# A change to a kernel

A Trainium2 kernel in Tile. Each change is traced through the code before it is run; then its result is given, and at the end why.

## The inputs

From the reference program:

~~~python
D_MODEL = 1024
BATCH = 1
SEQ = 2048
DEPTH = 1
GRID_W = 64
CTX_LEN = 256
N_DIR = 2
CONV_W = 4
EPS = 1e-6
D_MIX = D_MODEL
D_FF = 4 * D_MODEL
GDN_HD = 64
GDN_WIDTH = 3 * D_MODEL // 8
GDN_HEADS = GDN_WIDTH // GDN_HD
GDN_CHUNK = 64
LRU_WIDTH = D_MODEL // 4
LRU_BLOCKS = 4
LRU_BW = LRU_WIDTH // LRU_BLOCKS
LRU_C = 8.0
RWKV_WIDTH = D_MIX - GDN_WIDTH - LRU_WIDTH
RWKV_HD = 64
RWKV_HEADS = RWKV_WIDTH // RWKV_HD
RWKV_DECAY_RANK = 64
RWKV_A_RANK = 64
RWKV_G_RANK = 128
RWKV_GN_EPS = 6.4e-4
RWKV_SIZES = (RWKV_WIDTH, RWKV_WIDTH, RWKV_WIDTH, N_DIR * RWKV_DECAY_RANK, N_DIR * RWKV_A_RANK, RWKV_G_RANK)
RWKV_IN = sum(RWKV_SIZES)
IN_SIZES = (3 * GDN_WIDTH, GDN_WIDTH, N_DIR * GDN_HEADS, N_DIR * GDN_HEADS, LRU_WIDTH, LRU_WIDTH, RWKV_IN)
D_IN = sum(IN_SIZES)
kernel_name = "hybrid_gdn_rglru_rwkv7_prefix_dit"
F32 = jnp.float32
_first_inputs = setup_inputs
_narrow_inputs = setup_inputs
~~~

The reference program's inputs, by name, type and shape:

~~~text
x: float32 [1, 2048, 1024]
c: float32 [1, 1024]
ctx: float32 [1, 256, 1024]
c_ctx: float32 [1024]
ada_w: float32 [1, 1024, 6144]
ada_b: float32 [1, 6144]
norm_mix_pre: float32 [1, 1024]
norm_mix_post: float32 [1, 1024]
norm_ffn_pre: float32 [1, 1024]
norm_ffn_post: float32 [1, 1024]
w_in: float32 [1, 1024, 3608]
gdn_conv: float32 [1, 4, 1152]
gdn_a_log: float32 [1, 2, 6]
gdn_dt_bias: float32 [1, 2, 6]
gdn_norm: float32 [1, 64]
lru_conv: float32 [1, 4, 256]
lru_conv_b: float32 [1, 256]
lru_wa: float32 [1, 2, 4, 64, 64]
lru_ba: float32 [1, 2, 256]
lru_wx: float32 [1, 2, 4, 64, 64]
lru_bx: float32 [1, 2, 256]
lru_lambda: float32 [1, 2, 256]
rwkv_mu: float32 [1, 1536]
rwkv_w0: float32 [1, 2, 384]
rwkv_w_up: float32 [1, 2, 64, 384]
rwkv_a0: float32 [1, 2, 384]
rwkv_a_up: float32 [1, 2, 64, 384]
rwkv_g_up: float32 [1, 128, 384]
rwkv_k_k: float32 [1, 384]
rwkv_k_a: float32 [1, 384]
rwkv_r_k: float32 [1, 6, 64]
rwkv_gn_w: float32 [1, 384]
rwkv_gn_b: float32 [1, 384]
w_out: float32 [1, 1024, 1024]
ffn_up: float32 [1, 1024, 4096]
ffn_down: float32 [1, 4096, 1024]
~~~

## The kernel

This version passes the check below. Parts that the changes do not touch are left out, as marked.

~~~python
from contextlib import ExitStack
from itertools import chain, zip_longest
import concourse.bass as bass
import concourse.tile as tile
from concourse import mybir
F32 = mybir.dt.float32
F32R = mybir.dt.float32r
I32 = mybir.dt.int32
AF = mybir.ActivationFunctionType
ALU = mybir.AluOpType
PSUM = bass.MemoryType.PSUM
DRAM = bass.MemoryType.DRAM
ADD, SUB, MUL = ALU.add, ALU.subtract, ALU.mult
# ... lines 14 to 17 left out
T = SEQ + CTX
NP = 9
# ... lines 20 to 24 left out
GW = 384
LW = 256
RW = 384
C_Z, C_BA, C_LX, C_LG, C_RW = 1152, 1536, 1560, 1816, 2072
NCH = T // 64
# ... lines 30 to 35 stand in the diff
    "ht": ([128, KD, HPAD], F32),
    "modc": ([128, 2, KD], F32),
    "gp2": ([128, D], F32),
    "kq": ([2, 128, NCH, 2, 3, 64], F32),
    "kv": ([2, 128, NCH, 2, 192], F32),
    "zs": ([128, 3, SEQ], F32),
    "ba": ([24, T], F32),
# ... lines 43 to 57 stand in the diff
}
class K:
    def __init__(self, tc, d, es):
        self.tc, self.nc, self.d = tc, tc.nc, d
        nc = self.nc
        self.V, self.A, self.G, self.PE, self.S = nc.vector, nc.scalar, nc.gpsimd, nc.tensor, nc.sync
        self.const = es.enter_context(tc.tile_pool(name="const", bufs=1))
# ... lines 65 to 68 left out
        self.ident = c.tile([128, 128], F32, name="ident")
        self.G.memset(self.ident, 0.0)
        self.G.affine_select(self.ident, self.ident, pattern=[[-1, 128]], compare_op=ALU.not_equal,
# ... lines 72 to 85 left out
    def act(self, out, in_, f, scale=1.0, bias=None, acc=None):
        kw = {}
# ... lines 88 to 107 left out
    def tt(self, e, out, a, b, op):
        return e.tensor_tensor(out=out, in0=a, in1=b, op=op)
    def ts(self, e, out, a, s1, op0, s2=None, op1=None):
# ... lines 111 to 113 left out
    def stt(self, out, a, s, b, op0, op1):
        return self.V.scalar_tensor_tensor(out=out, in0=a, scalar=s, in1=b, op0=op0, op1=op1)
    def rms(self, pool, ss, n, eps):
        V = self.V
# ... lines 118 to 124 left out
        for _ in range(4):
# ... lines 126 to 128 left out
    def mm(self, out, l, r, start=True, stop=True):
        self.last = self.PE.matmul(out, l, r, start=start, stop=stop).ins
    def params(self):
        d, S, tc = self.d, self.S, self.tc
# ... lines 133 to 137 left out
        with tc.tile_pool(name="par", bufs=1) as p, tc.tile_pool(name="parp", bufs=2, space=PSUM) as pp:
            for nm, rows in (("A", rowsA), ("B", rowsB)):
# ... lines 140 to 144 left out
                for k, r in rows:
                    src = d[k]
# ... lines 147 to 160 left out
def ada_first(k, pp, tag):
# ... lines 162 to 170 left out
    with k.tc.tile_pool(name="adaw", bufs=4, reuse_waits="tile") as p:
# ... lines 172 to 192 left out
ADA_W = 128
def ada_part(k, j, q, w):
    c0 = j * D + ADA_W * q
    src = k.d["ada_w"][0, :, c0:c0 + ADA_W].rearrange("(k p) f -> p k f", p=128)
    for a in range(2):
        k.G.dma_start(out=w[a], in_=src[:, 4 * a:4 * a + 4, :])
# ... lines 199 to 208 left out
    k.S.dma_start(out=out, in_=k.d["ada_b"][0:1, j * D + c0:j * D + c0 + ADA_W].to_broadcast([128, ADA_W]))
    k.S.dma_start(out=gr, in_=k.d[gain][0:1, c0:c0 + ADA_W].to_broadcast([128, ADA_W]))
# ... lines 211 to 234 left out
def make_h(k, w, pp, tag):
# ... lines 236 to 238 left out
    k.S.dma_start(out=d["ht"][:, :, 0:2], in_=zf[:, :, 0:2])
    k.S.dma_start(out=d["ht"][:, :, 258:261], in_=zf[:, :, 0:3])
    k.S.dma_start(out=d["ht"][:, :, 2309:2312], in_=zf[:, :, 0:3])
    def load(p):
        xt = []
        for i in range(2):
            t = w.tile([128, D], F32, name="mhx", bufs=2)
            src = d["ctx"][0, 128 * i:128 * i + 128, :] if p == 0 else \
                d["x"][0, 256 * (p - 1) + 128 * i:256 * (p - 1) + 128 * i + 128, :]
            k.S.dma_start(out=t, in_=src)
            xt.append(t)
        return xt
# ... lines 251 to 276 left out
    k.S.dma_start(out=raw, in_=src)
# ... lines 278 to 280 left out
class Proj:
    def __init__(self, k, es, tag, psb=2, u=4, hb=3, raw=4, side="right"):
# ... lines 283 to 315 left out
    def load(self, p):
        k = self.k
        out = []
        o = poff(p)
        for q in range(0, KD, self.u):
            raw, hh, hl = self.raw(F32), self.hp.tile([128, self.u, PW], F32R, name="hh"), self.raw(F32R)
            k.S.dma_start(out=raw, in_=k.d["ht"][:, q:q + self.u, o:o + PW])
            for a in range(0, self.u, 2):
                x = slice(a, a + 2)
                k.A.copy(hh[:, x, :], raw[:, x, :])
                k.tt(k.G, hl[:, x, :], raw[:, x, :], hh[:, x, :], SUB)
            out.append((hh, hl))
        return out
    def parts(self, f, h, a=0, b=PW):
        k = self.k
        ps = self.pp.tile([128, 512], F32, name="proj")
# ... lines 332 to 338 left out
    def products(self, ps, f, h, kk, a, b):
        hh, hl = h[kk // self.u]
        m = self.hi[f].shape[2]
        for n, (w, x) in enumerate(((self.hi[f], hh), (self.hi[f], hl), (self.lo[f], hh))):
            self.k.mm(ps[0:m, 0:b - a], w[:, kk, :], x[:, kk % self.u, a:b], kk == 0 and n == 0, kk == KD - 1 and n == 2)
    def feats(self, fs, h, a=0, b=PW):
        ps = [self.pp.tile([128, 512], F32, name="proj") for _ in fs]
        for kk in range(KD):
            for p, f in zip(ps, fs):
                self.products(p, f, h, kk, a, b)
        return ps
def drain(parts):
    while True:
# ... lines 352 to 356 left out
    k.act(out, ps, AF.Ln, scale=scale, bias=eps)
    k.act(out, out, AF.Exp, scale=-0.5)
def to_rows(k, pool, work, dst, src, tag):
    n = work.tile([128, 2, 2, 3, 64], F32, name="rows", tag=tag, bufs=1)
    for b in range(2):
        ps = pool.tile([128, 3, 2, 64], F32, name="nps", tag="sm")
        for pr in range(3):
            k.PE.transpose(ps[:, pr].rearrange("p a x -> p (a x)"), src[:, pr, 128 * b:128 * b + 128], k.ident)
        (k.A.copy if b == 0 else k.V.tensor_copy)(n[:, :, b], ps.rearrange("p r a x -> p a r x"))
# ... lines 366 to 374 stand in the diff
    c4 = lambda v: v.rearrange("p r (n t) -> p r n t", t=64)
    pj = Proj(k, es, "g", u=2, hb=5, raw=5)
    w = es.enter_context(tc.tile_pool(name="gfw", bufs=2, side="right"))
    gt = chain(gates(k), decays(k, sm))
    rest = ada_rest(k, es.enter_context(k.tc.tile_pool(name="adr", bufs=1, side="right")), sm, "sm")
    def rows(p, y, a):
        to_rows(k, sm, w, d["kv"][0, :, 4 * p:4 * p + 4, a, :], y, "gsq")
    def normed(p, y, sq, s):
        scale = 64.0 if s else 1.0
        k.table("natural_log_exp_and_others")
        for a, b in ((0, 2), (2, 3)):
            ps = sm.tile([128, 2, 256], F32, name="gssq", tag="sm")
            for j in range(a, b):
                k.mm(ps[:, j - a, :], k.ones2, sq[:, j, :])
# ... lines 389 to 391 left out
        k.tt(V, yk.rearrange("p c j t -> p j c t"), c4(y), c4(sq), MUL)
        yr = w.tile([128, 4, 3, 64], F32, name="gyr", bufs=1)
        V.tensor_copy(yr, yk[:, :, :, ::-1])
        for dd, v in enumerate((yk, yr)):
# ... lines 396 to 401 left out
    before = None
    tiles = lambda c: [(c + 128 * j, 128) for j in range(3)]
# ... lines 404 to 439 left out
        for _, p, h in pj.passes([[(C_LX + 128 * j, 128) for j in range(4)]]):
# ... lines 441 to 447 left out
def gdn_gates(k):
    N = 4
    with ExitStack() as es:
        pj = Proj(k, es, "z", psb=2)
        w = es.enter_context(k.tc.tile_pool(name="zfw", bufs=N, side="right"))
        wait = []
        for _, p, h in pj.passes([[(C_Z + 128 * j, 128) for j in range(3)]]):
            for j in range(3 if p else 0):
                ps = yield from pj.parts(j, h, 2, 258)
                x = w.tile([128, 256], F32, name="z")
                k.A.copy(x, ps[:, 0:256])
                wait.append((x, p, j))
                if len(wait) == N - 1 or p == NP - 1 and j == 2:
                    k.table("sigmoid_and_others")
                if k.tables == "sigmoid_and_others":
                    for x, p_, j_ in wait:
                        z = w.tile([128, 256], F32, name="zt", bufs=1)
                        k.act(z, x, AF.Tanh, scale=0.5)
                        k.stt(z, z, 1.0, x, ADD, MUL)
# ... lines 467 to 469 left out
def turns(*parts):
    for _ in zip_longest(*parts):
        yield
def rwkv_out(k, w, pp, tag):
    d, tc, V, A, G, pc = k.d, k.tc, k.V, k.A, k.G, k.pc
    for p in PIECES:
        t = slice(256 * p, 256 * p + 256)
# ... lines 477 to 484 stand in the diff
            ps = pp.tile([128, 2, 256], F32, name="rops", tag=tag)
            for j in range(a, b):
                k.mm(ps[:, j - a, :], k.ones2, y[:, :, j, :])
            for j in range(a, b):
                k.stt(c4(o)[:, j], c4(ps)[:, j - a], -1.0 / 64, y[:, :, j, :], MUL, ADD)
# ... lines 490 to 492 left out
        for a, b in ((0, 2), (2, 3)):
            ps = pp.tile([128, 2, 256], F32, name="rops", tag=tag)
            for j in range(a, b):
                k.mm(ps[:, j - a, :], k.ones2, o2[:, j, :])
# ... lines 497 to 500 left out
        k.S.dma_start(out=o, in_=d["bv"][:, :, t])
        k.tt(G, o2, o2, o, ADD)
        k.tt(G, o2, o2, rg, MUL)
        k.S.dma_start(out=d["ro"][:, :, t], in_=o2)
        yield
def gates(k):
    d, tc, V, A, G = k.d, k.tc, k.V, k.A, k.G
    es = ExitStack()
    p = es.enter_context(tc.tile_pool(name="gt", bufs=1, side="right"))
    def col(name, dd):
        t = p.tile([54, 1], F32, name=f"{name}{dd}")
        k.S.dma_start(out=t, in_=d[name][0, dd, :].rearrange("(h o) -> h o", o=1).unsqueeze(1).to_broadcast([6, 9, 1]))
# ... lines 513 to 518 left out
        k.S.dma_start(out=d["gb"][a, dd].rearrange("h (n t) -> (h n) t", t=256), in_=x)
    msk = p.tile([54, 16, 16], F32, name="msk")
    G.memset(msk, 1.0)
    for dd in range(2):
        b = p.tile([54, 256], F32, name="b", tag=("gsps", "c")[dd])
        k.S.dma_start(out=b, in_=d["ba"][6 * dd:6 * dd + 6, :].rearrange("h (n t) -> (h n) t", t=256))
# ... lines 525 to 528 left out
    for dd in range(2):
# ... lines 530 to 533 left out
        k.S.dma_start(out=x, in_=d["ba"][12 + 6 * dd:18 + 6 * dd, :].rearrange("h (n t) -> (h n) t", t=256))
# ... lines 535 to 555 left out
        pre = p.tile([54, 4, 4], F32, name="pre")
# ... lines 557 to 575 left out
def decays(k, pp):
    d, V, G = k.d, k.V, k.G
    es = ExitStack()
    w = es.enter_context(k.tc.tile_pool(name="gd", bufs=1, side="right"))
    neg = w.tile([128, 64], F32, name="neg")
    rows = w.tile([64, 4, 2, 64], F32, name="rows")
    G.memset(neg, 0.0)
    for h in HALF:
        G.affine_select(neg[h], neg[h], pattern=[[1, 64]], compare_op=ALU.is_ge, fill=-1e30, base=0, channel_multiplier=-1)
    G.memset(rows, 0.0)
    gb = d["gb"][0:3].rearrange("a d h t -> (a d h) t")
    for p in range(NP):
        for par in range(2):
            o = 32 * (1 - par)
            src = gb[par::2, 256 * p:256 * p + 256].rearrange("x (c t) -> x c t", t=64)
            for q in range(2):
                k.S.dma_start(out=rows[o:o + 18, :, q, :], in_=src)
        ps = pp.tile([128, 4, 64], F32, name="gdps", tag="sm")
# ... lines 594 to 596 left out
        for par in range(2):
            V.tensor_copy(cols[HALF[par]], ps[HALF[par], :, 32 * par:32 * par + 18])
        k.S.dma_start(out=d["gc"][:, 4 * p:4 * p + 4], in_=cols)
        yield
        for dd in range(2):
            dm = w.tile([128, 3, 4, 64], F32, name="dm")
            for par in range(2):
                src = d["gb"][0, dd, par::2, 256 * p:256 * p + 256].rearrange("h (c t) -> h c t", t=64)
# ... lines 605 to 617 left out
RW_TILES = [9, 10, 11, 3, 4, 5, 6, 7, 8, 0, 1, 2]
def rwkv_sweep(k, pj, pss, beside):
    d, tc, V, A, G = k.d, k.tc, k.V, k.A, k.G
    pc = k.pc
    with ExitStack() as es:
        c1 = es.enter_context(tc.tile_pool(name="rc", bufs=1, reuse_waits="tile"))
        w = es.enter_context(tc.tile_pool(name="rw", bufs=1, reuse_waits="tile"))
        psn = es.enter_context(tc.tile_pool(name="rsn", bufs=2, space=PSUM))
# ... lines 626 to 644 left out
        for nm in ("rwkv_w_up", "rwkv_a_up", "rwkv_g_up"):
            up = c1.tile([128, RW], F32, name=nm)
            src = d[nm][0]
# ... lines 648 to 651 left out
        c4 = lambda t: t.rearrange("p a (n t) -> p a n t", t=64)
        def lerp(h, fs, outs):
            at = [RW_TILES.index(f) for f in fs]
            tiles = pj.feats(at, h, 1, 259) if fs[-1] == RW_TILES[-1] else (drain(pj.parts(t, h, 1, 259)) for t in at)
# ... lines 656 to 660 left out
        for i, p in enumerate(RW_ORDER):
# ... lines 662 to 670 left out
            if lat:
# ... lines 672 to 674 left out
                for j in range(3):
                    ps = pss.tile([128, 512], F32, name="rps")
                    k.mm(ps[:, 0:256], gup[:, 128 * j:128 * j + 128], x3[:, 2, :])
                    A.copy(g[:, j, :], ps[:, 0:256])
                k.S.dma_start(out=d["rg"][:, :, t0 - 256:t0], in_=g)
# ... lines 680 to 683 left out
            rn = w.tile([128, 3, 256], F32, name="rn", tag="e3")
# ... lines 685 to 688 left out
            for a, b in ((0, 2), (2, 3)):
                ps = pss.tile([128, 2, 256], F32, name="rps")
                for j in range(a, b):
                    k.mm(ps[:, j - a, :], k.ones2, rn[:, j, :])
                k.act(rn[:, a:b, :], ps[:, 0:b - a, :], AF.Ln, bias=1e-6)
            k.act(rn, rn, AF.Exp, scale=-0.5)
            for _ in range(2 if i == 0 else 1):
                next(beside, None)
            for j in range(3):
# ... lines 698 to 707 stand in the diff
                c = w.tile([128, 3, 256], F32, name="c")
                e3 = w.tile([128, 3, 256], F32, name="e3")
                lw = w.tile([128, 3, 256], F32, name="lw")
                ta = w.tile([128, 3, 256], F32, name="ta")
                hs = slice(64 * dd, 64 * dd + 64)
                for up, x, b, o in ((wup, x3[:, 0, :], hw0, lw), (aup, x3[:, 1, :], ha0, ta)):
                    for j in range(3):
                        ps = pss.tile([128, 512], F32, name="rps")
                        k.mm(ps[:, 0:256], up[hs, 128 * j:128 * j + 128], x[hs, :])
                        k.act(o[:, j, :], ps[:, 0:256], AF.Tanh, scale=0.5, bias=b[:, 3 * dd + j:3 * dd + j + 1])
                k.ts(V, lw, lw, -0.5 * E05, MUL, -0.5 * E05, ADD)
                m = fl(rst)[:, dd:dd + 768]
                f = (lambda t: t[:, ::-1]) if dd else (lambda t: t)
                V.tensor_tensor_scan(out=f(fl(c)), data0=f(m), data1=f(fl(lw)), initial=0.0, op0=MUL, op1=ADD)
                k.tt(G, lw, c, lw, SUB)
# ... lines 723 to 732 stand in the diff
                kd = w.tile([128, 3, 256], F32, name=f"kd{dd}")
# ... lines 734 to 748 stand in the diff
                k.tt(G, kds[0], kds[0], r, MUL)
                bv = w.tile([128, 3, 256], F32, name="bv", tag="g")
                for j in range(3):
                    ps = pss.tile([128, 512], F32, name="rps")
                    k.mm(ps[:, 0:256], ork[:, j, :], kds[0][:, j, :])
                    k.tt(V, bv[:, j, :], ps[:, 0:256], v[:, j, :], MUL)
                k.S.dma_start(out=d["bv"][:, :, t0 - 256:t0], in_=bv)
def front(k):
    with ExitStack() as es:
        pj = Proj(k, es, "r", psb=3, u=2, hb=6, raw=6, side="left")
        pss = es.enter_context(k.tc.tile_pool(name="rss", bufs=3, space=PSUM))
        parts = make_h(k, es.enter_context(k.tc.tile_pool(name="mh", bufs=1, side="right")), pss, "rps")
        next(parts)
        ada_first(k, pss, "rps")
        for _ in range(3):
            next(parts)
        pj.weights([(C_RW + 128 * f, 128) for f in RW_TILES])
        rwkv_sweep(k, pj, pss, parts)
def softplus(k, p, x, n, m, tag):
    V = k.V
    e = p.tile([n, m], F32, name=tag + "e")
    r = p.tile([n, m], F32, name=tag + "r")
    s2 = p.tile([n, m], F32, name=tag + "s")
# ... lines 772 to 784 left out
class Lru:
# ... lines 786 to 810 left out
        k.S.dma_start(out=k.d["gg"][:, j, 256 * p - 256:256 * p], in_=u)
    def run(self, es):
        k, w = self.k, self.w
        d, tc, V, A, G, pc = k.d, k.tc, k.V, k.A, k.G, k.pc
        toks = [(0, CTX)] + [(CTX + 512 * i, 512) for i in range(4)]
        c1 = es.enter_context(tc.tile_pool(name="lc", bufs=1, side="right"))
# ... lines 817 to 843 left out
        def scans(j, xc):
            hs = self.x[j][:, 0:SEQ]
            last, seen = [0.0, 0.0], set()
            for g in (slice(0, 2), slice(2, 3), slice(3, 4), slice(4, 5)):
                both = []
                k.table("sigmoid_and_others")
                for dd in range(2):
                    i4 = 2 * dd + j
                    r, iv, th = [c1.tile([128, 768], F32, name=f"{nm}{dd}") for nm in ("lr", "li", "lth")]
                    at, q = [], 0
# ... lines 854 to 881 left out
                for m in range(g.stop - g.start):
                    for dd, (r, iv, th, at, _) in enumerate(both):
                        f = (lambda v: v[:, ::-1]) if dd else (lambda v: v)
                        o, n, _, s = at[m]
                        l = slice(o - CTX, o - CTX + n)
                        first = o > 0 and o not in seen
# ... lines 888 to 913 left out
def chunk_of(dd, n):
    b, i = divmod(n, 4)
    return 4 * piece_of(dd, b) + (i if dd == 0 else 3 - i)
class Lanes:
    def __init__(self, k, es):
        self.k = k
        self.p = es.enter_context(k.tc.tile_pool(name="ln", bufs=1, side="right"))
    def invert(self, mu, y, n, psp, upper=False):
        k = self.k
        V, G, A = k.V, k.G, k.A
        q = [slice(32 * i, 32 * i + 32) for i in range(4)]
        fst, snd = (q[0], q[2]), (q[1], q[3])
        c0, c1 = slice(0, 32), slice(32, 64)
# ... lines 927 to 950 left out
        V.transpose(out=x.rearrange("p u i -> p i u"), in_=yl)
        yield True
        for part, cc in ((slice(0, 128), c1), (fst[0], c0), (fst[1], c0)):
            V.transpose(out=y[part, :, cc].rearrange("p u i -> p i u"), in_=sw(yl[part]))
        for u0 in range(0, n, 16):
            m = min(16, n - u0)
            pc = psp.tile([128, 16, 32], F32, name="lmc", tag="lm")
            for u in range(m):
                for f, s in zip(fst, snd):
                    k.mm(pc[s, u, :], mo[f, u0 + u, :], x[f, u0 + u, :])
            yield False
            c = self.p.tile([128, 16, 32], F32, name="lc")
            for s in snd:
                A.copy(c[s, 0:m, :], pc[s, 0:m, :])
            py = psp.tile([128, 16, 32], F32, name="lmy", tag="lm")
            for u in range(m):
                for f, s in zip(fst, snd):
                    k.mm(py[f, u, :], c[s, u, :], y[s, u0 + u, c1])
            for f in fst:
                A.copy(y[f, u0:u0 + m, c1], py[f, 0:m, :])
            yield False
class Rounds:
    def __init__(self, sizes):
        self.sizes, self.at, self.ends = sizes, [], []
        for q, m in enumerate(sizes):
            self.at += [(q, u) for u in range(m)]
# ... lines 977 to 994 stand in the diff
        if inv is None or held and taken < rounds.free(begun - 3):
            return False
        held = next(inv, None)
        if held is None:
            inv, made = None, begun
        return True
# ... lines 1001 to 1017 stand in the diff
        while made < rounds.need(n):
# ... lines 1019 to 1034 stand in the diff
            if inverse():
                yield
            if next(ahead, False):
                yield
    k.step = NCH
def gdn_mixer(k, es, ln):
    rounds = Rounds([24] + 6 * [32])
    d, tc, V, A, G = k.d, k.tc, k.V, k.A, k.G
    half = HALF
    c1 = es.enter_context(tc.tile_pool(name="gc1", bufs=1, side="right"))
    colt = c1.tile([128, NCH, 18], F32, name="colt")
    k.S.dma_start(out=colt, in_=d["gc"])
    mu = c1.tile([128, 32, 64], F32, name="mu")
    ys = [c1.tile([128, 32, 64], F32, name=f"y{i}") for i in range(2)]
    ld = es.enter_context(tc.tile_pool(name="gld", bufs=2, side="right"))
    w = es.enter_context(tc.tile_pool(name="gmw", bufs=3, side="right"))
    ch = es.enter_context(tc.tile_pool(name="gch", bufs=2, side="right"))
    psg = es.enter_context(tc.tile_pool(name="gpg", bufs=1, space=PSUM, side="right"))
    psl = es.enter_context(tc.tile_pool(name="gpl", bufs=1, space=PSUM, side="right"))
    psc = es.enter_context(tc.tile_pool(name="gpc", bufs=2, space=PSUM, side="right"))
    for t in (mu, *ys):
        G.memset(t, 0.0)
    ee, late = {}, {}
    def gram(dd, n):
        c = chunk_of(dd, n)
        kq = ld.tile([128, 3, 64], F32, name="kq")
        dm = ld.tile([128, 3, 64], F32, name="dm", bufs=3)
        k.S.dma_start(out=kq, in_=d["kq"][dd, :, c, 0])
        k.S.dma_start(out=dm, in_=d["dm"][dd, :, c])
        k.tt(G, dm, dm, colt[:, c, 12 + 3 * dd:15 + 3 * dd].unsqueeze(2).to_broadcast([128, 3, 64]), MUL)
        ps = psg.tile([128, 3, 64], F32, name="gg")
# ... lines 1066 to 1072 stand in the diff
        c = chunk_of(dd, n)
        sl = c % 2
        if n % 2 == 0:
            e = w.tile([128, 3, 128], F32, name="e")
            t = 128 * (c // 2)
            for par in range(2):
                src = d["gb"][3, dd, par::2, t:t + 128].unsqueeze(0).to_broadcast([64, 3, 128])
                k.S.dma_start(out=e[half[par]], in_=src)
            ee[dd] = e
        e = ee[dd][:, :, 64 * sl:64 * sl + 64]
        kq = ld.tile([128, 2, 3, 64], F32, name="kqe", bufs=4)
        qa = ld.tile([128, 2, 3, 64], F32, name="qa", bufs=4)
        kv = ld.tile([128, 2, 3, 64], F32, name="kv", bufs=4)
        kn, vn = kv[:, 0], kv[:, 1]
        dm = ld.tile([128, 3, 64], F32, name="dml", bufs=2)
        k.S.dma_start(out=kq, in_=d["kq"][dd, :, c])
        k.S.dma_start(out=dm, in_=d["dm"][dd, :, c])
        k.S.dma_start(out=kv, in_=d["kv"][dd, :, c].rearrange("p a (r x) -> p a r x", x=64))
        ps = psc.tile([128, 3, 64], F32, name="gps")
        for r in range(3):
            for par in range(2):
                k.mm(ps[half[1 - par], r, :], kq[half[par], 0, r, :], kq[half[par], 1, r, :])
        for par in range(2):
            h, o = half[par], half[1 - par]
            k.tt(V, qa[o, par], ps[o], dm[o], MUL)
            k.tt(G, qa[h, par], kq[h, 1], e[h], MUL)
        k.tt(G, kq[:, 0], kq[:, 0], e, MUL)
        for r in range(3):
            k.act(kn[:, r, :], kn[:, r, :], AF.Copy, scale=colt[:, c, 6 + 3 * dd + r:7 + 3 * dd + r])
        late[dd, n] = (kq, qa, vn, kn, e[:, :, 63:64])
    st = []
    for dd in range(2):
# ... lines 1105 to 1107 left out
    def step(dd, n):
        kq, qa, vn, kn, el = late.pop((dd, n))
        c = chunk_of(dd, n)
        s, s2 = st[dd], ch.tile([128, 2, 3, 64], F32, name=f"s{dd}")
        st[dd] = s2
        z = psc.tile([128, 3, 64], F32, name="gps")
        for r in range(3):
            for par in range(2):
                h, o = half[par], half[1 - par]
                k.mm(z[o, r, :], kq[h, 0, r, :], s[h, par, r, :])
        r_ = ch.tile([128, 3, 64], F32, name=f"r{dd}", bufs=1)
        k.tt(V, r_, vn, z, SUB)
        se = ch.tile([128, 3, 64], F32, name=f"se{dd}", bufs=1)
        for par in range(2):
            h = half[par]
            k.tt(G, se[h], s[h, par], el[h].to_broadcast([64, 3, 64]), MUL)
        yield
        v = psc.tile([128, 3, 64], F32, name="gps")
        for r in range(3):
            for o in half:
                q, u = rounds.lane(dd, n, r)
                k.mm(v[o, r, :], ys[q % 2][o, u, :], r_[o, r, :])
        bt = colt[:, c, 12 + 3 * dd:15 + 3 * dd].unsqueeze(2).to_broadcast([128, 3, 64])
        for par in range(2):
            o = half[1 - par]
            k.tt(V, s[o, par], v[o], bt[o], MUL)
        yield
        ds = psc.tile([128, 3, 64], F32, name="gps")
        for r in range(3):
            for par in range(2):
                h, o = half[par], half[1 - par]
                k.mm(ds[h, r, :], kn[o, r, :], s[o, par, r, :])
        for par in range(2):
            h = half[par]
            k.tt(V, s2[h, par], se[h], ds[h], ADD)
        yield
        if n >= 4:
            out = psl.tile([128, 3, 64], F32, name="gout", tag="lm")
            for r in range(3):
                for par in range(2):
                    k.mm(out[half[par], r, :], s[:, par, r, :], qa[:, par, r, :])
            os = ch.tile([128, 3, 64], F32, name=f"o{dd}")
# ... lines 1150 to 1163 stand in the diff
    G.memset(msk, 1.0)
    for eq in range(2):
# ... lines 1166 to 1270 stand in the diff
    for _ in main:
        owe += k.rate
        while owe >= 1.0:
            owe -= 1.0
# ... lines 1275 to 1288 stand in the diff
            rec = Lru(k, e2)
            yield from lru_features(k, rec)
            with ExitStack() as e3:
                run = rec.run(e3)
                yield next(run)
                first = OutWeights(k, range(6))
                yield from turns(run, chain(gdn_gates(k), first.load(e1)))
        k.rate = rate
        last = OutWeights(k, range(6, KD))
        yield from last.load(e1)
        yield from out_proj(k, e1, {**first.at, **last.at})
PIECES = [3, 4, 2, 5, 1, 6, 0, 7]
class OutWeights:
    def __init__(self, k, rows):
        self.k, self.rows, self.at = k, rows, {}
    def load(self, es):
        k = self.k
        w = es.enter_context(k.tc.tile_pool(name=f"wo{self.rows[0]}", bufs=1))
        for kk in self.rows:
            hi, lo = [w.tile([128, D], F32R, name=f"o{x}{kk}") for x in ("hi", "lo")]
            for c in (slice(a, a + 256) for a in range(0, D, 256)):
                split(k, (k.V, k.G)[kk % 2], k.d["w_out"][0, 128 * kk:128 * kk + 128, c],
                      w.tile([128, 256], F32, name="oraw"), hi[:, c], lo[:, c])
            self.at[kk] = hi, lo
            yield
def out_proj(k, es, wo):
    d, tc, V, A, G = k.d, k.tc, k.V, k.A, k.G
# ... lines 1316 to 1319 left out
    k.S.dma_start(out=mc, in_=d["modc"])
    gp = w.tile([128, D], F32, name="ogp")
    k.S.dma_start(out=gp, in_=d["gp2"])
# ... lines 1323 to 1335 left out
        for dd in range(2):
            k.S.dma_start(out=go[:, dd], in_=d["go"][dd, :, t.start // 64:t.stop // 64])
        for y, src in ((z, d["zs"]), (mx[:, 3:5, :], d["lo"]), (mx[:, 5:8, :], d["ro"])):
# ... lines 1339 to 1342 left out
        ps = pp.tile([128, 3, 128], F32, name="ops")
# ... lines 1344 to 1361 left out
        k.S.dma_start(out=x, in_=d["x"][0, t, :])
# ... lines 1363 to 1390 left out
        k.S.dma_start(out=d["x1"][t, :], in_=x)
# ... lines 1392 to 1412 left out
        k.S.dma_start(out=d["h2"][:, :, tokens(i)], in_=h)
# ... lines 1414 to 1433 left out
def ffn(k):
    d, tc, V, A, G = k.d, k.tc, k.V, k.A, k.G
    NF = DFF // 128
    RB, UB, DB = 3, 4, 5
    with ExitStack() as es:
        pool = lambda name, bufs, **kw: es.enter_context(tc.tile_pool(name=name, bufs=bufs, reuse_waits="tile", side="right", **kw))
# ... lines 1440 to 1502 left out
        for hf in range(2):
            pieces = PIECES[4 * hf:4 * hf + 4]
            accs = [c2.tile([128, D], F32, name=f"facc{tt}") for tt in range(8)]
            for f2 in range(NF // 2):
                if hf == 0 and 4 <= f2 < 4 + D // ADA_W:
                    gate(f2 - 4)
                acts, downs = zip(*[up(2 * f2 + fi, h) for fi in range(2)])
                end = f2 == NF // 2 - 1
                if end and hf == 0:
                    h = tokens(PIECES[4:8])
                for tt in range(8):
                    g, c = tt // 4, slice(128 * (tt % 4), 128 * (tt % 4) + 128)
                    for oh in range(2):
                        s = slice(512 * oh, 512 * oh + 512)
                        ps = pd.tile([128, 512], F32, name="fdn")
                        n = 0
                        for fi in range(2):
                            for a, b in ((0, 0), (0, 1), (1, 0)):
                                k.mm(ps, acts[fi][a][:, g, c], downs[fi][b][:, s], n == 0, n == 5)
                                n += 1
                        if f2 == 0:
                            V.tensor_copy(accs[tt][:, s], ps)
                        else:
                            k.tt(V, accs[tt][:, s], accs[tt][:, s], ps, ADD)
                    if end:
# ... lines 1528 to 1535 stand in the diff
        "lru_wx", "lru_bx", "lru_lambda", "rwkv_mu", "rwkv_w0", "rwkv_w_up", "rwkv_a0", "rwkv_a_up", "rwkv_g_up",
        "rwkv_k_k", "rwkv_k_a", "rwkv_r_k", "rwkv_gn_w", "rwkv_gn_b", "w_out", "ffn_up", "ffn_down"]
def kernel(**inputs):
    import numpy as _np
    import concourse.bacc as _bacc
# ... lines 1541 to 1548 left out
    with tile.TileContext(nc, schedule_with_timeline_sim=True) as tc, ExitStack() as es:
        dr = es.enter_context(tc.tile_pool(name="dr", bufs=1, space=DRAM))
# ... lines 1551 to 1555 left out
~~~

## The check

Each version is built for the chip and then run in the instruction-level simulator with its race detector on. The run must end, and the outputs must be finite and agree with the reference within bounds. A version can fail by a data race, a semaphore race, a deadlock, NaN or inf, wrong values, a read of memory that it has not written, or a refusal by the build. The simulator fills memory that was never written with NaN and refuses most reads of bytes that still belong to an earlier tile. Tile gives a tile its slot at its first write; tiles of one tag take their slots in the order in which the code first writes them, while other ready work may be reordered; a deadlock over slots is found when the kernel is built.

## Change 1, to the kernel above

~~~diff
--- before.py
+++ after.py
@@ -30,6 +30,9 @@
 HALF = (slice(0, 64), slice(64, 128))
 TABLED = (AF.Exp, AF.Ln, AF.Tanh, AF.Sigmoid, AF.Silu, AF.Sqrt)
 E05 = 0.6065306597126334
+def steps_of(dd, p):
+    b = p if dd == 0 or p == 0 else NP - p
+    return slice(4 * b, 4 * b + 4)
 def poff(p):
     return 0 if p == 0 else 259 + 256 * (p - 1)
 SCRATCH = {
@@ -43,15 +46,14 @@
     "gb": ([4, 2, 6, T], F32),
     "gc": ([128, NCH, 18], F32),
     "dm": ([2, 128, NCH, 3, 64], F32),
-    "pk": ([2, 128, NCH, 3, 4, 64], F32),
-    "we": ([2, 128, 3, NCH], F32),
-    "vr": ([2, 128, NCH, 2, 192], F32),
+    "pk": ([128, NCH, 2, 3, 4, 64], F32),
+    "vr": ([128, NCH, 2, 192], F32),
     "bv": ([128, 3, SEQ], F32),
     "rg": ([128, 3, SEQ], F32),
     "gg": ([128, 2, SEQ], F32),
     "lo": ([128, 2, SEQ], F32),
     "ro": ([128, 3, SEQ], F32),
-    "yo": ([2, 128, NCH - 4, 3, 64], F32),
+    "yo": ([128, 2, NCH - 4, 3, 64], F32),
     "go": ([2, 128, NCH - 4, 3, 64], F32),
     "x1": ([SEQ, D], F32),
     "h2": ([128, KD, SEQ], F32),
@@ -366,9 +368,14 @@
     for c in range(2):
         for par in range(2):
             k.S.dma_start(out=dst[HALF[1 - par], c::2, :], in_=n[HALF[c], par].rearrange("p b r x -> p b (r x)"))
-def backwards(k, rows):
-    to, src = [rows(i).rearrange("(a t) c x -> a t (c x)", t=64) for i in (1, 0)]
-    k.S.dma_start(out=to, in_=src[:, ::-1, :])
+def backwards(k, rows, turn=False):
+    if not turn:
+        to, src = [rows(i).rearrange("(a t) c x -> a t (c x)", t=64) for i in (1, 0)]
+        k.S.dma_start(out=to, in_=src[:, ::-1, :])
+        return
+    for c in range(4):
+        to, src = [rows(i)[:, j].rearrange("(a t) x -> a t x", t=64) for i, j in ((1, 3 - c), (0, c))]
+        k.S.dma_start(out=to, in_=src[:, ::-1, :])
 def gdn_features(k, es, sm):
     d, tc, V, A, G = k.d, k.tc, k.V, k.A, k.G
     cw = k.pc["gdn_conv"]
@@ -477,8 +484,8 @@
         y, o, rg = [w.tile([128, 3, 256], F32, name=f"ro{n}") for n in range(3)]
         y0, c4 = y, lambda v: v.rearrange("p r (c t) -> p r c t", t=64)
         y, y2 = [x.rearrange("p r t -> p (r t)").rearrange("p (c r t) -> p c r t", r=3, t=64) for x in (y, o)]
-        for x, src in ((y, d["yo"][0]), (y2, d["yo"][1])):
-            k.S.dma_start(out=x, in_=src[:, 4 * p:4 * p + 4])
+        for x, src in ((y, d["yo"][:, 0, 4 * p:4 * p + 4]), (y2, d["yo"][:, 1, 28 - 4 * p:32 - 4 * p][:, ::-1])):
+            k.S.dma_start(out=x.rearrange("p c r t -> p c (r t)"), in_=src.rearrange("p c r t -> p c (r t)"))
         k.S.dma_start(out=rg, in_=d["rg"][:, :, t])
         k.tt(G, y, y, y2, ADD)
         for a, b in ((0, 2), (2, 3)):
@@ -698,10 +705,9 @@
                 k.stt(kk[:, j, :], kx[:, j, :], pc["rwkv_k_k"][:, j:j + 1], rn[:, j, :], MUL, MUL)
             three(6, v)
             three(0, r)
-            vr = d["vr"][0, :, 4 * p:4 * p + 4]
-            to_rows(k, psn, w, vr[:, :, 0, :], v, "c")
-            k.S.dma_start(out=vr[:, :, 1, :], in_=vr[:, :, 0, :])
-            backwards(k, lambda i: d["vr"][i, :, 4 * p:4 * p + 4].rearrange("p c a x -> p c (a x)"))
+            vr = lambda dd: d["vr"][:, steps_of(dd, p), dd]
+            to_rows(k, psn, w, vr(0), v, "c")
+            backwards(k, vr, True)
             kds = []
             for dd in range(2):
                 pk = w.tile([128, 4, 3, 4, 64], F32, name="pk")
@@ -723,10 +729,8 @@
                 k.act(e3, c, AF.Exp, scale=-1.0)
                 k.act(lw, lw, AF.Exp)
                 k.act(c, c, AF.Exp)
-                we = w.tile([128, 3, 4], F32, name="we", bufs=2)
-                V.tensor_copy(we, c4(c)[:, :, :, 0 if dd else 63])
-                k.S.dma_start(out=d["we"][dd, :, :, 4 * p:4 * p + 4], in_=we)
-                rv = (lambda t: t[:, :, :, ::-1]) if dd else (lambda t: t)
+                rv = (lambda t: t[:, :, ::-1, ::-1]) if dd else (lambda t: t)
+                V.tensor_copy(k.wend[:, steps_of(dd, p), dd, :].rearrange("p n r -> p r n"), rv(c4(c))[:, :, :, 63])
                 at = lambda a: pk[:, :, :, a, :].rearrange("p n r t -> p r n t")
                 k.tt(V, at(0), rv(c4(kk)), rv(c4(lw)), MUL)
                 k.tt(V, at(3), rv(c4(r)), rv(c4(c)), MUL)
@@ -734,15 +738,13 @@
                 for j in range(3):
                     k.ts(V, kd[:, j, :], ta[:, j, :], ka5[:, j:j + 1], MUL, kb5[:, j:j + 1], ADD)
                 k.tt(G, kd, kd, kx, MUL)
-                k.tt(V, at(1), rv(c4(kd)), rv(c4(e3)), MUL)
+                k.tt(V, at(2), rv(c4(kd)), rv(c4(e3)), MUL)
                 for j in range(3):
                     k.stt(e3[:, j, :], kk[:, j, :], -0.5, e3[:, j, :], MUL, MUL)
                 for j in range(3):
-                    k.stt(pk[:, :, j, 2, :], rv(c4(ta))[:, j], 1.0, rv(c4(e3))[:, j], ADD, MUL)
-                k.S.dma_start(out=d["pk"][dd, HALF[1], 4 * p:4 * p + 4], in_=pk[HALF[1]])
-                for a, to in enumerate((0, 2, 1, 3)):
-                    k.S.dma_start(out=d["pk"][dd, HALF[0], 4 * p:4 * p + 4, :, to, :].rearrange("p n r t -> p (n r) t"),
-                                  in_=pk[HALF[0], :, :, a, :].rearrange("p n r t -> p (n r) t"))
+                    k.stt(pk[:, :, j, 1, :], rv(c4(ta))[:, j], 1.0, rv(c4(e3))[:, j], ADD, MUL)
+                k.S.dma_start(out=d["pk"][:, steps_of(dd, p), dd].rearrange("p n r a t -> p n (r a t)"),
+                              in_=pk.rearrange("p n r a t -> p n (r a t)"))
                 kds.append(kd)
             if lat:
                 k.tt(G, kds[0], kds[0], kds[1], ADD)
@@ -977,18 +979,18 @@
             self.ends.append(len(self.at))
     def lane(self, dd, n, r):
         return self.at[6 * n + 3 * dd + r]
-    def runs(self, dd, n):
+    def runs(self, first, n):
         r = 0
-        while r < 3:
-            q, u = self.lane(dd, n, r)
-            m = min(3 - r, self.sizes[q] - u)
+        while r < n:
+            q, u = self.at[first + r]
+            m = min(n - r, self.sizes[q] - u)
             yield q, slice(u, u + m), slice(r, r + m), u + m == self.sizes[q]
             r += m
     def need(self, n):
         return self.lane(1, n, 2)[0] + 1
     def free(self, q):
         return -(-self.ends[q] // 6) if q >= 0 else 0
-def chains(k, rounds, gram, load, lanes, step, lead):
+def chains(k, rounds, gram, load, lanes, step, lead, early):
     inv, begun, made, held, taken = None, 0, 0, False, 0
     def inverse():
         nonlocal inv, made, held
@@ -1001,17 +1003,16 @@
     def operands():
         nonlocal inv, begun, held
         for n in range(NCH):
-            for dd in range(2):
-                while 2 * n + dd >= 2 * taken + lead:
-                    yield False
-                for q in gram(dd, n):
-                    yield True
-                    if q is not None:
-                        while inv is not None:
-                            if not inverse():
-                                yield False
-                        inv, begun, held = lanes(q, rounds.sizes[q]), begun + 1, False
-                        inverse()
+            while n >= taken + lead:
+                yield False
+            for q in gram(n):
+                yield True
+                if q is not None:
+                    while inv is not None:
+                        if not inverse():
+                            yield False
+                    inv, begun, held = lanes(q, rounds.sizes[q]), begun + 1, False
+                    inverse()
     ahead = operands()
     loaded = 0
     for n in range(NCH):
@@ -1019,16 +1020,14 @@
             a, b = next(ahead, False), inverse()
             assert a or b
             yield
-        while loaded < min(n + 2, NCH) and loaded == 0:
-            for dd in range(2):
-                load(dd, loaded)
+        while loaded < min(n + early, NCH):
+            load(loaded)
             loaded += 1
         k.step = n
-        for m, _ in enumerate(zip(*[step(dd, n) for dd in range(2)])):
+        for m, _ in enumerate(step(n)):
             yield
             if m == 1 and loaded < NCH:
-                for dd in range(2):
-                    load(dd, loaded)
+                load(loaded)
                 loaded += 1
             if m == 3:
                 taken = n + 1
@@ -1066,7 +1065,7 @@
         for r in range(3):
             for par in range(2):
                 k.mm(ps[half[1 - par], r, :], kq[half[par], r, :], kq[half[par], r, :])
-        for q, u, r, end in rounds.runs(dd, n):
+        for q, u, r, end in rounds.runs(6 * n + 3 * dd, 3):
             k.stt(mu[:, u, :], ps[:, r, :], -1.0, dm[:, r, :], MUL, MUL)
             yield q if end else None
     def load(dd, n):
@@ -1150,14 +1149,17 @@
             A.copy(os[:, :, ::-1] if dd else os, out)
             k.S.dma_start(out=d["go"][dd, :, c - 4], in_=os)
         yield
-    return chains(k, rounds, gram, load, lambda q, m: ln.invert(mu, ys[q % 2], m, psl), step, 20)
+    def both(f):
+        return lambda n: [f(dd, n) for dd in range(2)]
+    return chains(k, rounds, lambda n: chain(*both(gram)(n)), both(load), lambda q, m: ln.invert(mu, ys[q % 2], m, psl),
+                  lambda n: zip(*both(step)(n)), 10, 1)
 def rwkv_mixer(k, es, ln, psg):
-    rounds = Rounds(9 * [24])
+    rounds = Rounds([24] + 6 * [32])
     d, tc, V, A, G = k.d, k.tc, k.V, k.A, k.G
     half = HALF
     c1 = es.enter_context(tc.tile_pool(name="rc1", bufs=1))
-    ld = es.enter_context(tc.tile_pool(name="rld", bufs=16))
-    ch = es.enter_context(tc.tile_pool(name="rch", bufs=2))
+    ld = es.enter_context(tc.tile_pool(name="rld", bufs=3))
+    ch = es.enter_context(tc.tile_pool(name="rch", bufs=1))
     psl = es.enter_context(tc.tile_pool(name="rpl", bufs=1, space=PSUM))
     psc = es.enter_context(tc.tile_pool(name="rpc", bufs=2, space=PSUM))
     msk = c1.tile([128, 2, 64], F32, name="msk")
@@ -1166,105 +1168,111 @@
         for h in half:
             G.affine_select(msk[h, eq, :], msk[h, eq, :], pattern=[[1, 64]], compare_op=ALU.is_ge,
                             fill=0.0, base=eq - 1, channel_multiplier=-1)
+    mask = lambda h, eq: msk[h, eq:eq + 1, :].to_broadcast([h.stop - h.start, 6, 64])
     mu = c1.tile([128, 32, 64], F32, name="mu")
     ys = [c1.tile([128, 32, 64], F32, name=f"y{i}") for i in range(2)]
     for t in (mu, *ys):
         G.memset(t, 0.0)
-    wend = c1.tile([128, 2, 3, NCH], F32, name="wend")
-    k.S.dma_start(out=wend, in_=d["we"].rearrange("d p r c -> p d r c"))
-    pre, late = {}, {}
-    def gram(dd, n):
-        c = chunk_of(dd, n)
-        am = ld.tile([128, 2, 3, 64], F32, name="am")
-        zl = ld.tile([128, 2, 3, 64], F32, name="zl")
-        pk = ld.tile([128, 3, 4, 64], F32, name="pk", bufs=2)
-        k.S.dma_start(out=pk, in_=d["pk"][dd, :, c])
-        ges = [psg.tile([128, 3, 128], F32, name=f"rg{par}", tag="sm") for par in range(2)]
-        for r in range(3):
-            for h, ge in zip(half, ges):
-                k.mm(ge[:, r, :], pk[h, r, 1:3, :].rearrange("p a t -> p (a t)"), pk[h, r, 0:4:3, :])
-        for par, ge in enumerate(ges):
+    all_ = slice(0, 128)
+    late, states = {}, {}
+    units = [(u, par) for u in range(6) for par in range(2)]
+    def gram(n):
+        pb = ld.tile([128, 6, 2, 64], F32, name="pb")
+        k.S.dma_start(out=pb.rearrange("p u a t -> p u (a t)"),
+                      in_=d["pk"][:, n, :, :, 0:2, :].rearrange("p e r a t -> p (e r) (a t)"))
+        ps = psg.tile([128, 6, 64], F32, name="rm", tag="sm")
+        for u, par in units:
+            h = half[par]
+            k.mm(ps[h, u, :], pb[h, u, 1, :], pb[h, u, 0, :])
+        for q, at, u, end in rounds.runs(6 * n, 6):
+            A.copy(mu[:, at, :], ps[:, u, :])
+            yield q if end else None
+    def values(n):
+        sv = ld.tile([128, 4, 6, 64], F32, name="sv")
+        to, vr = sv.rearrange("p a u x -> p a (u x)"), d["vr"][:, n].rearrange("p e x -> p (e x)")
+        k.S.dma_start(out=to[half[1], 0:2], in_=vr[half[1]].unsqueeze(1).to_broadcast([64, 2, 384]))
+        k.S.dma_start(out=to[half[0], 2], in_=vr[half[0]])
+        k.S.dma_start(out=to[half[1], 3], in_=vr[half[0]])
+        states[n] = sv
+    def load(n):
+        pk = ld.tile([128, 6, 4, 64], F32, name="pk")
+        k.S.dma_start(out=pk.rearrange("p u a t -> p (u a t)"), in_=d["pk"][:, n].rearrange("p e r a t -> p (e r a t)"))
+        values(n)
+        if n == 0:
+            for par in range(2):
+                G.memset(states[0][half[par], 2 * par], 0.0)
+        zl = ld.tile([128, 2, 6, 64], F32, name="zl")
+        am = ld.tile([128, 2, 2, 3, 64], F32, name="am")
+        ps = psg.tile([128, 6, 64], F32, name="rkp", tag="sm")
+        for u, par in units:
+            k.mm(ps[half[1 - par], u, :], pk[half[par], u, 2, :], pk[half[par], u, 0, :])
+        for par in range(2):
             h, o = half[par], half[1 - par]
             A.copy(zl[h, par], pk[h, :, 0, :])
-            k.tt(V, am[:, par], ge[:, :, 64:128], msk[:, 1:2, :].to_broadcast([128, 3, 64]), MUL)
-            k.tt(V, zl[o, par], ge[o, :, 0:64], msk[o, 0:1, :].to_broadcast([64, 3, 64]), MUL)
-        pre[dd, n] = (am, zl)
-        for q, u, r, end in rounds.runs(dd, n):
-            for h, ge in zip(half, ges):
-                A.copy(mu[h, u, :], ge[h, r, 0:64])
-            yield q if end else None
-    def values(dd, n):
-        return d["vr"][dd, :, chunk_of(dd, n)].rearrange("p a (r x) -> p a r x", x=64)
-    st = []
-    for dd in range(2):
-        s = ch.tile([128, 2, 3, 64], F32, name=f"s{dd}")
-        k.S.dma_start(out=s, in_=values(dd, 0))
-        for par in range(2):
-            G.memset(s[half[par], par], 0.0)
-        st.append(s)
-    def load(dd, n):
-        c = chunk_of(dd, n)
-        uv = ld.tile([128, 2, 3, 64], F32, name="uv", bufs=3)
-        k.S.dma_start(out=uv, in_=values(dd, n))
-        kbr = ld.tile([128, 3, 3, 64], F32, name="kbr", bufs=4)
-        k.S.dma_start(out=kbr, in_=d["pk"][dd, :, c, :, 1:4, :])
-        kw, rt = kbr[:, :, 0:2, :], kbr[:, :, 2, :]
-        kbn = ld.tile([128, 3, 128], F32, name="kbn", bufs=3)
-        k.tt(G, kw, kw, wend[:, dd, :, c:c + 1].unsqueeze(3).to_broadcast([128, 3, 2, 64]), MUL)
-        tp = psc.tile([128, 3, 128], F32, name="rps")
-        for r in range(3):
-            k.PE.transpose(tp[:, r, :], kw[:, r].rearrange("p a t -> p (a t)"), k.ident)
-        A.copy(kbn, tp)
-        late[dd, n] = (*pre.pop((dd, n)), kbn, uv, rt)
-    def step(dd, n):
-        am, zl, kbn, uv, rt = late.pop((dd, n))
-        c = chunk_of(dd, n)
-        s, s2 = st[dd], ch.tile([128, 2, 3, 64], F32, name=f"s{dd}")
-        st[dd] = s2
-        if n + 1 < NCH:
-            k.S.dma_start(out=s2, in_=values(dd, n + 1))
-        z = psc.tile([128, 3, 64], F32, name="rps")
-        for r in range(3):
-            for par in range(2):
-                k.mm(z[half[par], r, :], zl[:, par, r, :], s[:, par, r, :])
-        zz = ch.tile([128, 3, 64], F32, name=f"zz{dd}", bufs=1)
+            k.tt(V, zl[o, par], ps[o], mask(o, 0), MUL)
+        for dd in range(2):
+            ps = psg.tile([128, 2, 3, 64], F32, name="rbk", tag="sm")
+            for r in range(3):
+                for par in range(2):
+                    h, u = half[par], 3 * dd + r
+                    k.mm(ps[:, par, r, :], pk[h, u, 1:3, :].rearrange("p a t -> p (a t)"), pk[h, u, 3, :])
+            k.tt(V, am[:, dd].rearrange("p a r t -> p (a r) t"), ps.rearrange("p a r t -> p (a r) t"), mask(all_, 1), MUL)
+        kw = ld.tile([128, 6, 128], F32, name="kw", bufs=2)
+        k.tt(G, kw, pk[:, :, 1:3, :].rearrange("p u a t -> p u (a t)"),
+             k.wend[:, n].rearrange("p e r -> p (e r)").unsqueeze(2).to_broadcast([128, 6, 128]), MUL)
+        kbn = ld.tile([128, 6, 128], F32, name="kbn")
+        for dd in range(2):
+            tp = psg.tile([128, 3, 128], F32, name="rtp", tag="sm")
+            for r in range(3):
+                k.PE.transpose(tp[:, r, :], kw[:, 3 * dd + r, :], k.ident)
+            A.copy(kbn[:, 3 * dd:3 * dd + 3, :], tp)
+        late[n] = am, zl, kbn, pk
+    def step(n):
+        am, zl, kbn, pk = late.pop(n)
+        sv = states.pop(n)
+        z = psc.tile([128, 6, 64], F32, name="rps")
+        for u, par in units:
+            k.mm(z[half[par], u, :], zl[:, par, u, :], sv[:, 2 * par, u, :])
+        zz = ch.tile([128, 6, 64], F32, name="zz")
         V.tensor_copy(zz, z)
-        se = ch.tile([128, 3, 64], F32, name=f"se{dd}", bufs=1)
+        se = ch.tile([128, 6, 64], F32, name="se")
         for par in range(2):
             h = half[par]
-            k.tt(G, se[h], s[h, par], wend[h, dd, :, c:c + 1].to_broadcast([64, 3, 64]), MUL)
-        yield
-        u = psc.tile([128, 3, 64], F32, name="rps")
-        for r in range(3):
-            for h in half:
-                q, at = rounds.lane(dd, n, r)
-                k.mm(u[h, r, :], ys[q % 2][h, at, :], zz[h, r, :])
-        V.tensor_copy(uv[half[0], 0], u[half[0]])
-        A.copy(uv[half[1], 1], u[half[1]])
-        yield
-        ds = psc.tile([128, 3, 64], F32, name="rps")
-        for r in range(3):
+            k.tt(G, se[h], sv[h, 2 * par],
+                 k.wend[h, n].rearrange("p e r -> p (e r)").unsqueeze(2).to_broadcast([64, 6, 64]), MUL)
+        yield
+        for dd in range(2):
+            us = psc.tile([128, 2, 3, 64], F32, name="rps")
+            for r in range(3):
+                for par in range(2):
+                    h, u = half[par], 3 * dd + r
+                    q, at = rounds.at[6 * n + u]
+                    k.mm(us[half[0], par, r, :], ys[q % 2][h, at, :], zz[h, u, :])
+            (A.copy if dd else V.tensor_copy)(sv[half[0], 1::2, 3 * dd:3 * dd + 3, :], us[half[0]])
+        yield
+        if n + 1 < NCH:
+            ds = psc.tile([128, 6, 64], F32, name="rps")
+            for u, par in units:
+                h = half[par]
+                k.mm(ds[h, u, :], kbn[:, u, h], sv[:, 2 * par + 1, u, :])
             for par in range(2):
                 h = half[par]
-                k.mm(ds[h, r, :], kbn[:, r, h], uv[:, par, r, :])
-        for par in range(2):
-            h = half[par]
-            k.tt(V, s2[h, par], se[h], ds[h], ADD)
+                k.tt(V, states[n + 1][h, 2 * par], se[h], ds[h], ADD)
         yield
         if n >= 4:
-            out = psl.tile([128, 3, 64], F32, name="rout", tag="lm")
-            for r in range(3):
-                for par in range(2):
-                    h = half[par]
-                    k.mm(out[h, r, :], s[h, par, r, :], rt[h, r, :], r == 0, False)
-            for r in range(3):
-                for par in range(2):
-                    k.mm(out[half[par], r, :], uv[:, par, r, :], am[:, par, r, :], False, r == 2)
-            os = ch.tile([128, 3, 64], F32, name=f"o{dd}")
-            A.copy(os[:, :, ::-1] if dd else os, out)
-            k.S.dma_start(out=d["yo"][dd, :, c - 4], in_=os)
-        yield
-    return chains(k, rounds, gram, load, lambda q, m: ln.invert(mu, ys[q % 2], m, psl, True), step, 16)
+            out = psl.tile([128, 6, 64], F32, name="rout", tag="lm")
+            for u, par in units:
+                h = half[par]
+                k.mm(out[h, u, :], sv[h, 2 * par, u, :], pk[h, u, 3, :], u == 0, False)
+            for u, par in units:
+                dd, r = divmod(u, 3)
+                k.mm(out[half[par], u, :], sv[:, 2 * par + 1, u, :], am[:, dd, par, r, :], False, u == 5)
+            os = ch.tile([128, 2, 3, 64], F32, name="o", bufs=2)
+            A.copy(os[:, 0], out[:, 0:3])
+            A.copy(os[:, 1, :, ::-1], out[:, 3:6])
+            A.dma_start(out=d["yo"][:, :, n - 4].rearrange("p e r t -> p e (r t)"), in_=os.rearrange("p e r t -> p e (r t)"))
+        yield
+    return chains(k, rounds, gram, load, lambda q, m: ln.invert(mu, ys[q % 2], m, psl, True), step, 12, 2)
 def weave(k, main, side, rate):
     k.step, k.rate = -1, rate
     owe = 0.0
@@ -1275,14 +1283,13 @@
             next(side, None)
     for _ in side:
         pass
-def middle(k, rates=(0.95, 1.0, 0.7)):
-    with ExitStack() as e1:
-        ln = Lanes(k, e1)
-        with ExitStack() as es:
-            sm = es.enter_context(k.tc.tile_pool(name="msm", bufs=3, space=PSUM))
-            weave(k, rwkv_mixer(k, es, ln, sm), gdn_features(k, es, sm), rates[0])
-        with ExitStack() as es:
-            weave(k, gdn_mixer(k, es, ln), others(k, rates[2]), rates[1])
+def mixed(k, ln, rate=0.95):
+    with ExitStack() as es:
+        sm = es.enter_context(k.tc.tile_pool(name="msm", bufs=3, space=PSUM))
+        weave(k, rwkv_mixer(k, es, ln, sm), gdn_features(k, es, sm), rate)
+def rest(k, ln, rates=(1.0, 0.7)):
+    with ExitStack() as es:
+        weave(k, gdn_mixer(k, es, ln), others(k, rates[1]), rates[0])
 def others(k, rate):
     with ExitStack() as e1:
         with ExitStack() as e2:
@@ -1528,8 +1535,13 @@
                         last(hf, tt, accs[tt], pieces)
 def body(tc, d, es):
     k = K(tc, d, es)
-    front(k)
-    middle(k)
+    with ExitStack() as e2:
+        with ExitStack() as e1:
+            k.wend = e1.enter_context(tc.tile_pool(name="we", bufs=1)).tile([128, NCH, 2, 3], F32, name="wend")
+            front(k)
+            ln = Lanes(k, e2)
+            mixed(k, ln)
+        rest(k, ln)
     ffn(k)
 _INS = ["x", "c", "ctx", "c_ctx", "ada_w", "ada_b", "norm_mix_pre", "norm_mix_post", "norm_ffn_pre", "norm_ffn_post",
         "w_in", "gdn_conv", "gdn_a_log", "gdn_dt_bias", "gdn_norm", "lru_conv", "lru_conv_b", "lru_wa", "lru_ba",
~~~

### Trace

1. Hunks in order.
- `steps_of` is new. Scratch `pk`, `vr` and `yo` become step-ordered, and `we` goes.
- `backwards` gains `turn`.
- `rwkv_out` reads `yo` in the new order.
- `rwkv_sweep` writes `vr`, `pk` and the SBUF tile `k.wend`; slots 1 and 2 of `pk` swap meaning.
- `Rounds.runs` takes a lane index, and `chains` takes whole-step callbacks plus `early`.
- `gdn_mixer` is wrapped with `both`.
- `rwkv_mixer` is rewritten: pools `rld` (3) and `rch` (1), PSUM tag `sm` in `psg`, `rps` in `psc`, `lm` in `psl`.
- `body` reorders the pools.

2. Do writer and reader agree on step order? For dd=1, p=1, `steps_of` gives b=8, steps 32..35. `chunk_of(1, n)` takes chunk `3 - i` in the piece, and `rv` now reverses both n and t. `piece_of` is left out; the mirror form fits. For `vr`, `backwards(..., True)` copies chunk c to 3-c with t reversed. For `yo`, latent piece p has b = 8-p, so n-4 starts at 28-4p, and `28 - 4 * p:32 - 4 * p][:, ::-1]` matches. p=0 gives 28:32 of 32. In bounds.

3. `wend`: `rv(c4(c))[:, :, :, 63]` is index 0 for dd=1, as before. All nine pieces fill 36 steps of [2, 3], written after `k.act(c, c, AF.Exp)`. The tile lives in e1 until `mixed` ends; every reader is in `rwkv_mixer`.

4. Operand meaning. Slot 0 is a, 1 is b, 2 is k, 3 is r. `rm` computes b^T a in `ps[h, u]`, the old `ge[h, r, 0:64]`. `rkp` gives k^T a in half[1-par], read by `zl[o, par]` with the strict mask. `rbk` rows are b in 0..63 and k in 64..127. `kbn` rows have the same order. `sv` slots 1 and 3 hold u in half 0 and V in half 1. Consistent.

5. Are all bytes of `sv` written? DMAs write half 1 of slots 0 and 1, half 0 of slot 2 and half 1 of slot 3. `to_rows` puts par 0 values in HALF[1], so the sources are right. State fills half 0 of slot 0 and half 1 of slot 2, by memset for n=0 and by `states[n + 1][h, 2 * par]` otherwise. `sv[half[0], 1::2, ...]` fills the rest before `ds` reads it. Nothing unwritten.

6. Slots. At n=0, `early` 2 loads 0 and 1; at m==1 load 2 follows, giving three live `sv`, `pk`, `zl`, `am`, `kbn`. At n=1, m==1, load 3 takes the slot of step 0, finished in code order. At n=35 nothing is loaded and `if n + 1 < NCH` guards the state. `kw` dies inside `load`. No cycle here.

7. Space. The `rld` triple set is 3072+6144+6144+3072+3072+3072 = 24576, times 3 = 73728, plus `kw` 6144 = 79872; `rch` is 1536+1536+2·1536 = 6144. Sum 86016. Old: 24576+24576+6144+4608+9216+4608 = 73728 plus 12288 = 86016. Equal. `front` grows by 864 bytes for `wend`, less the small `we` tile; its total cannot be formed.

8. Rounds [24, 6×32] sum to 216 = 6·36. Lane 56 falls at n=9, u=2, so `runs` splits one `rm` tile. Its later copy waits on the inversion's reads of `mu`, while `load` and the features want `sm` slots. Two other slots remain, and the copy needs none of them. Need(9)=3 asks for lanes to 87, n=14, below taken 9+12. The hold for round 2 is `free(0)`=4 and for round 3 `free(1)`=10. Both are reached.

9. gdn wrapper: 2n+dd ≥ 2·taken+20 equals n ≥ taken+10 for both dd. `chain(*both(gram)(n))` runs dd 0 then 1, and `early` 1 loads only step 0 ahead. Unchanged behaviour.

10. Accumulation in `rout`: the u==0 matmul of each half sets first_mm on its own quadrants. Later columns find clear bits and overwrite, then the K=128 matmuls add. Sound. Bank size is 384 fp32, 1536 bytes.

11. Row tiles against PSUM banks. Which PE rows feed which quadrants?
- `rm`: rows half[par] into half[par].
- `rkp`: rows half[par] into half[1-par].
- `z` and `rout`'s first group keep a distinct half per row tile, or use K=128.
- `rbk` differs: `k.mm(ps[:, par, r, :], pk[h, u, 1:3, :]..., pk[h, u, 3, :])` has K=64 on rows 0..63 for par 0 and rows 64..127 for par 1, and both write all 128 partitions of one bank, in adjacent instructions.

Is there a wait? None: both are PE instructions, back to back on one queue, writing one tile at disjoint columns. The tensor engine page has matmuls of different row groups running concurrently, starting about 4 ns apart, so queue order does not separate them. The removed code had `ges = [psg.tile(...) for par in range(2)]`, one bank per row tile.

12. The second such place is in `step`: `k.mm(us[half[0], par, r, :], ys[q % 2][h, at, :], zz[h, u, :])`. For dd=0, r=0: par 0 uses rows 0..63 into partitions 0..63, columns 0..63; par 1 uses rows 64..127 into the same partitions, columns 192..255. Same bank, same quadrants, tiles (0,0) and (64,0), no semaphore. The removed line wrote `u[h, r, :]` from rows `h`, each row tile to its own quadrants. It recurs in all 36 steps.

13. Engine rules elsewhere: GpSimd touches only SBUF in `kw` and `se`. VectorE reads one PSUM input each, and two-SBUF pairs share a start quadrant. `A.dma_start` of `o` is a plain HWDGE copy, with `bufs=2`. The removed `we` DMA needs no successor, since `k.wend` is tracked as a tile.

14. Weighing: indices, layouts, slots and rounds close. What stays open is steps 11 and 12, PE writes from two row tiles into one bank and quadrant with nothing between them. It holds on every schedule that keeps those neighbours together, and `rbk` of `load(0)` meets it first. The doubt is whether the check models concurrent row tiles; if it does not, the values are right and the version would pass. The forecast is a PSUM bank conflict.

Verdict before the run: it fails with a data race (chance of passing: 42 in 100).

### Result

The version failed with a data race.

~~~text
PsumBankConflict: PSUM bank conflict (core 0): PE WRITE(rbk_6346) and the earlier PE WRITE(rbk_6346) both use PSUM bank 1, partitions 0-31, and nothing orders them: the earlier instruction is PE instruction #3132 and engine PE is only synchronized with PE instructions through #3107. PSUM collision: two Tensor Engine matmuls from different row tiles (stationary operands at SBUF partitions 0 and 64, tiling mode 64x128) write the same PSUM bank quadrant (partitions 0-127 and 0-127) without ordering. The PE array runs different row tiles of one tiling mode concurrently; on trn2 this is NRT error 1004 (PSUM_COLLISION) at 4 or more fp32 columns per matmul and silently wrong sums at 1-2 columns.
Prior Instruction I-6347 :  PE Matmult wait:S[Activation_49]>=593 out=[dt.float32@rbk_6346_set:[[384, 128], [1, 64]]] in=[dt.float32@pk_6319_set+192:[[1536, 64], [1, 64]], dt.float32@pk_6319_set+64:[[1536, 64], [1, 128]]] start_tensor_calc=True stop_tensor_calc=True tile_size=(64, 128) tile_position=(0, 0) 
Current Instruction I-6348 :  PE Matmult out=[dt.float32@rbk_6346_set+192:[[384, 128], [1, 64]]] in=[dt.float32@pk_6319_set+98496:[[1536, 64], [1, 64]], dt.float32@pk_6319_set+98368:[[1536, 64], [1, 128]]] start_tensor_calc=True stop_tensor_calc=True tile_size=(64, 128) tile_position=(64, 0) 
~~~

## Trying a fix

Steps 11 and 12 found it. `rbk_6346`, bank 1: I-6347 is par 0, u 0; I-6348, at +192, is par 1, row tile 64. Both cover all quadrants unordered. `us` repeats the slip. Each row tile needs its own PSUM tile, so both places loop over `par`, six lanes per tile.

~~~diff
--- before.py
+++ after.py
@@ -1203,5 +1203,5 @@
                 G.memset(states[0][half[par], 2 * par], 0.0)
         zl = ld.tile([128, 2, 6, 64], F32, name="zl")
-        am = ld.tile([128, 2, 2, 3, 64], F32, name="am")
+        am = ld.tile([128, 2, 6, 64], F32, name="am")
         ps = psg.tile([128, 6, 64], F32, name="rkp", tag="sm")
         for u, par in units:
@@ -1211,11 +1211,10 @@
             A.copy(zl[h, par], pk[h, :, 0, :])
             k.tt(V, zl[o, par], ps[o], mask(o, 0), MUL)
-        for dd in range(2):
-            ps = psg.tile([128, 2, 3, 64], F32, name="rbk", tag="sm")
-            for r in range(3):
-                for par in range(2):
-                    h, u = half[par], 3 * dd + r
-                    k.mm(ps[:, par, r, :], pk[h, u, 1:3, :].rearrange("p a t -> p (a t)"), pk[h, u, 3, :])
-            k.tt(V, am[:, dd].rearrange("p a r t -> p (a r) t"), ps.rearrange("p a r t -> p (a r) t"), mask(all_, 1), MUL)
+        for par in range(2):
+            h = half[par]
+            ps = psg.tile([128, 6, 64], F32, name="rbk", tag="sm")
+            for u in range(6):
+                k.mm(ps[:, u, :], pk[h, u, 1:3, :].rearrange("p a t -> p (a t)"), pk[h, u, 3, :])
+            k.tt(V, am[:, par], ps, mask(all_, 1), MUL)
         kw = ld.tile([128, 6, 128], F32, name="kw", bufs=2)
         k.tt(G, kw, pk[:, :, 1:3, :].rearrange("p u a t -> p u (a t)"),
@@ -1242,12 +1241,11 @@
                  k.wend[h, n].rearrange("p e r -> p (e r)").unsqueeze(2).to_broadcast([64, 6, 64]), MUL)
         yield
-        for dd in range(2):
-            us = psc.tile([128, 2, 3, 64], F32, name="rps")
-            for r in range(3):
-                for par in range(2):
-                    h, u = half[par], 3 * dd + r
-                    q, at = rounds.at[6 * n + u]
-                    k.mm(us[half[0], par, r, :], ys[q % 2][h, at, :], zz[h, u, :])
-            (A.copy if dd else V.tensor_copy)(sv[half[0], 1::2, 3 * dd:3 * dd + 3, :], us[half[0]])
+        for par in range(2):
+            h = half[par]
+            us = psc.tile([128, 6, 64], F32, name="rps")
+            for u in range(6):
+                q, at = rounds.at[6 * n + u]
+                k.mm(us[half[0], u, :], ys[q % 2][h, at, :], zz[h, u, :])
+            (A.copy if par else V.tensor_copy)(sv[half[0], 2 * par + 1], us[half[0]])
         yield
         if n + 1 < NCH:
@@ -1266,6 +1264,5 @@
                 k.mm(out[h, u, :], sv[h, 2 * par, u, :], pk[h, u, 3, :], u == 0, False)
             for u, par in units:
-                dd, r = divmod(u, 3)
-                k.mm(out[half[par], u, :], sv[:, 2 * par + 1, u, :], am[:, dd, par, r, :], False, u == 5)
+                k.mm(out[half[par], u, :], sv[:, 2 * par + 1, u, :], am[:, par, u, :], False, u == 5)
             os = ch.tile([128, 2, 3, 64], F32, name="o", bufs=2)
             A.copy(os[:, 0], out[:, 0:3])
~~~

Each `rbk` and `us` tile now takes matmuls from one row tile only, and two live tiles never share a bank. A reused slot waits for its reader. Tile counts stay at two per loop, each PSUM tile holds 384 fp32 in one bank, and `am` keeps 3072 bytes. `rm` and `rkp` keep separate quadrants per row tile. The remaining risk is a wrong value or another conflict in the rewritten mixer that the first stop hid. Chance of passing: 85 in 100.

The patched version passed the check.

The run confirms that the version passes with `rbk` and `us` regrouped by `par`; it was not run on a chip, and neither regrouping was tested alone. The patch cures the fault: each `rbk` and each `us` tile now takes matmuls from one row tile only. Not every row tile needs its own PSUM tile: `rm`, `rkp` and the first matmuls of `rout` still put two row tiles into one tile, in separate quadrants. The six-lane merge stays. Given up in these two places is the alternation of the two row tiles from one matmul to the next. The printed code shows no other place to mend.

## Why change 1 failed

The page's measured error 1004 means that a run on a chip can fail too, and that this is not only a rule of the checker.

Before the change, `ges` gave each `par` its own tile, and `u[h, r, :]` kept each row tile in its own quadrants.

The trace in hindsight. Step 11 decided it, and step 14 rightly expected `rbk` to be met first. One statement is false: step 10 says "Bank size is 384 fp32, 1536 bytes", but that is the size of the tile `rout` per partition. A bank holds 512 fp32, 2 KiB, so the tile fits and step 10's conclusion stands. The result settles step 14's doubt whether the check models concurrent row tiles. The second place, in step 12, was not reached by the failing run; the patched version lacks it, since each `par` has its own `us` tile. Recounted: 86016 bytes in both versions, column offset 192, lane 56 at n=9, u=2, and holds of 4 and 10 all stand. Step 2 rested on the left-out `piece_of`, and step 7 left the total of `front` open. That neither does harm is supported by the pass of the patched version, which keeps both unchanged.

To carry over. When matmuls from different row tiles, such as K=64 ones from SBUF partitions 0 and 64, write one PSUM bank, check for each pair whether they share a quadrant there.
